# A change to a kernel

A Trainium2 kernel in raw Bass. Each change is traced through the code before it is run; then its result is given, and at the end why.

## The inputs

From the reference program:

~~~python
D_MODEL = 1024
BATCH = 1
SEQ = 256
DEPTH = 1
N_META = 16
GDN_HEADS = 8
GDN_DK = 128
GDN_DV = 128
CONV_WIDTH = 4
CHUNK = 64
ATT_HEADS = 8
ATT_KV_HEADS = 2
ATT_HD = 128
ATT_GROUP = ATT_HEADS // ATT_KV_HEADS
IDX_HEADS = 8
IDX_HD = 64
TOPK_MAX = 256
Q_BLOCK = 128
ROPE_THETA = 10000.0
D_FF = 4 * D_MODEL
EPS = 1e-6
GDN_QK_W = GDN_HEADS * GDN_DK
GDN_V_W = GDN_HEADS * GDN_DV
ATT_Q_W = ATT_HEADS * ATT_HD
ATT_KV_W = ATT_KV_HEADS * ATT_HD
SPLITS = (GDN_QK_W, GDN_QK_W, GDN_V_W, GDN_V_W, GDN_HEADS, GDN_HEADS,
          ATT_Q_W, ATT_KV_W, ATT_KV_W, IDX_HEADS * IDX_HD, IDX_HD, IDX_HEADS,
          D_MODEL, D_MODEL)
N_IN = sum(SPLITS)
DEPTH_2 = 2
HEAD_DIM = 64
MIX_HEADS = 12
MIX_WIDTH = MIX_HEADS * HEAD_DIM
MEM_HEADS = 4
MEM_WIDTH = MEM_HEADS * HEAD_DIM
MEM_LEN = 256
CONV_WIDTH_2 = 3
ROPE_DIM = HEAD_DIM // 4
ROPE_THETA_2 = 500000.0
MOBA_BLOCK = 256
MOBA_TOPK = 3
MOBA_Q_CHUNK = 16
D_FF_2 = 2816
N_EXPERTS = 8
TOP_K = 2
LN_EPS = 1e-5
def setup_inputs(seed=0):
    out = dict(first_inputs(seed))
    for name, value in second_inputs(seed + 1).items():
        if name != "x":
            out[name + "_2"] = value
    return out
def setup_inputs(seed=0):
    import zlib
    import numpy as np
    out = dict(_drawn_inputs(seed))
    spreads = {}
    factors = {'post_mlp_norm': 2.806}
    for name, (base, spread) in spreads.items():
        noise = np.random.default_rng([zlib.crc32(name.encode()), seed]).standard_normal(out[name].shape)
        drawn = base * np.exp(spread * noise) if base else spread * noise
        out[name] = jnp.asarray(drawn.astype(out[name].dtype))
    for name, factor in factors.items():
        out[name] = (out[name] * factor).astype(out[name].dtype)
    return out
~~~

## The kernel

This version passes the check below. Parts that the changes do not touch are left out, as marked.

~~~python
from contextlib import ExitStack
import numpy as np
import concourse.bass as bass
from concourse import mybir
F32 = mybir.dt.float32
F32R = mybir.dt.float32r
I32 = mybir.dt.int32
U32 = mybir.dt.uint32
ALU = mybir.AluOpType
ACT = mybir.ActivationFunctionType
AX = mybir.AxisListType.X
P = 128
NM = 16
SEQ = 256
# ... lines 15 to 84 left out
        self.now, self.passed, self.cast, self.last, self.tallied = None, {}, {}, None, None
    def stage(self, name):
        self.now = f"{self.name}_{name}"
    def did(self, *events):
        n = self.counts.total[self.now] = self.counts.total.get(self.now, 0) + 1
        self.last = (self.now, n)
        for ev in events:
            self.counts.value[ev] = (self.now, n)
        return self.sem(self.now), 1
# ... lines 94 to 100 left out
    def wait_ge(self, *events):
        for ev in events:
            name, n = self.counts.value.get(ev, (None, 0)) if isinstance(self.e, Idle) else self.counts.value[ev]
            if n > self.passed.get(name, 0):
                self.passed[name] = n
                self.e.wait_ge(self.sem(name), n)
    def wait_all(self, name):
        self.wait_ge(*[("end", name, other) for other in ("pe", "dve", "act", "pool")])
class Banks:
# ... lines 110 to 113 left out
        self.turn, self.held, self.at, self.kept = 0, {}, {}, []
    def take(self, q, *key, keep=False):
        b = self.turn
        while b in self.kept:
            b = (b + 1) % len(self.banks)
        if keep:
            self.kept.append(b)
        self.turn = (b + 1) % len(self.banks)
        if b in self.held:
            q.wait_ge(*self.read.get(self.held[b], {}))
        self.held[b] = key
        self.at[key] = b
        return self.banks[b]
    def __call__(self, *key):
        return self.banks[self.at[key]]
    def full(self, *key):
        self.kept.remove(self.at[key])
    def drop(self, key, *events):
        for ev in events:
            self.read.setdefault(key, {})[ev] = True
# ... lines 134 to 138 left out
        self.tag, self.blocks, self.at, self.slot, self.before = tag, [], {}, [], []
    def add(self, name, parts, shape):
        self.at[name] = len(self.blocks)
        self.blocks.append((parts, shape))
# ... lines 143 to 149 left out
def program(nc, A, cst, out):
    off, ncst = layout()
    ctx = ExitStack()
    with ctx:
# ... lines 154 to 165 left out
        C = sb("consts", [P, ncst])
# ... lines 167 to 173 left out
        plays, banks = emit(A, cst, out, sem, counts, off, arena, arena_r, ring, ring_r, hi_ring, C, vec, sm, posi, ix, flag, bank)
# ... lines 175 to 183 left out
        def _(e):
            pe(e)
        @block.vector
        def _(e):
            dve(e)
        @block.scalar
        def _(e):
            act(e)
        @block.gpsimd
        def _(e):
            pool(e)
        @block.sync
        def _(e):
            sp(e)
def emit(A, cst, out, sem, counts, off, arena, arena_r, ring, ring_r, hi_ring, C, vec, sm, posi, ix, flag, bank):
    def cc(name, a=0, b=None):
        o, n = off[name]
        return C[:, o + a:o + (n if b is None else b)]
# ... lines 202 to 207 left out
    def at(o, *dims, of=arena):
        n = int(np.prod(dims))
        assert o + n <= ARN, o + n
        return shaped(of[:, o:o + n], dims)
# ... lines 212 to 216 left out
    def bc(ap, n):
        return ap.unsqueeze(1).to_broadcast([P, n, P])
# ... lines 219 to 224 left out
    B = Banks([b[:, :] for b in bank])
    nX = Pair(*[shaped(ring_r[:, NRAW * BLK + 8 * T * j:NRAW * BLK + 8 * T * (j + 1)], (8, T)) for j in range(2)])
    X = Pair(nX.hi[:, :, 0:SEQ], nX.lo[:, :, 0:SEQ])
    ident, ones = cc("ident"), cc("ones")
    def source(w, k0, nk, c0, gw):
        return w[k0 * P:(k0 + nk) * P, c0:c0 + gw].rearrange("(k p) n -> p k n", p=P)
    def whole(v):
        return v
    W, WO = Weights("w"), Weights("o")
    win = A["w_in"][0]
    def weigh(name, w, c0, ncols):
        for g in range(ncols // 256):
            W.add((name, g), [(whole, source(w, 0, 8, c0 + 256 * g, 256))], (8, 256))
    def weigh_rows(name, w, KT):
        for hf in range(2):
# ... lines 240 to 254 left out
    W.blocks[0] = ([(lambda v, h=h: v[:, 4 * h:4 * h + 4, :], source(win, 4 * h, 4, C_IN["gk"], 256)) for h in range(2)], (8, 256))
# ... lines 256 to 260 left out
    for name in ("aq", "gate_a", "gate_b"):
        weigh(name, win, C_IN[name], 1024)
    weigh("wa", A["w_branch_gdn"][0], 0, 1024)
    weigh("wb", A["w_branch_dsa"][0], 0, 1024)
    weigh_rows("wo", A["w_out"][0], 8)
    for layer in range(2):
        weigh(("mk", layer), A["w_mem_kv_2"][layer], 0, 256)
        weigh(("mv", layer), A["w_mem_kv_2"][layer], 256, 256)
    weigh("mlp_up", A["w_up"][0], 0, 4096)
    weigh_rows("mlp_dn", A["w_down"][0], 32)
    weigh("uc", A["w_in_a_2"][0], 768, 768)
    weigh("uh", A["w_in_a_2"][0], 1536, 768)
    weigh(("qm", 0), A["w_in_a_2"][0], 2304, 256)
    weigh("ub", A["w_in_a_2"][0], 0, 768)
    weigh_rows(("o", 0), A["w_o_2"][0], 8)
    for j in range(11):
# ... lines 277 to 286 stand in the diff
    weigh_experts(WO)
    W.place(first_expert, NRAW, [NRAW, NRAW + 1] + [(first_expert + j) % NRAW for j in range(NRAW)])
    WO.place(0, NRAW, list(range(NBIG)))
# ... lines 290 to 293 left out
    def sp_blocks(q, of):
        for i, (parts, (k, n)) in enumerate(of.blocks):
            a = of.slot[i] * BLK
            slot = shaped(ring[:, a:a + k * n], (k, n))
            if of.before[i] is not None:
                q.wait_ge(("used", of.tag, of.before[i]))
# ... lines 300 to 309 left out
    def act_high(q, upto, of=None):
        of = of or W
        for i in range(q.cast.get(of.tag, 0), min(upto, len(of.blocks) - 1) + 1):
            m = int(np.prod(of.blocks[i][1]))
            a, b = of.slot[i] * BLK, (i % NHI) * BLK
            q.wait_ge(("in", of.tag, i))
            if i >= NHI:
                q.wait_ge(("used", of.tag, i - NHI))
            q.e.copy(hi_ring[:, b:b + m], ring[:, a:a + m]).then_inc(*q.did(("hi", of.tag, i)))
            q.cast[of.tag] = i + 1
    POOL_LOW = [W.at["aq", r] for r in range(1, 4)]
    def dve_low(q, upto, of=None):
        of = of or W
        for i in range(q.cast.get(of.tag, 0), min(upto, len(of.blocks) - 1) + 1):
            m = int(np.prod(of.blocks[i][1]))
            a, b = of.slot[i] * BLK, (i % NHI) * BLK
            q.cast[of.tag] = i + 1
            if of is W and i in POOL_LOW:
                continue
            q.wait_ge(("hi", of.tag, i))
            q.e.tensor_tensor(ring_r[:, a:a + m], ring[:, a:a + m], hi_ring[:, b:b + m].bitcast(F32), ALU.subtract).then_inc(*q.did(("lo", of.tag, i)))
# ... lines 331 to 336 left out
        q.e.matmul(ps, a[0], b[0], start=first, stop=False)
        q.e.matmul(ps, a[0], b[1], start=False, stop=False)
        return q.e.matmul(ps, a[1], b[0], start=False, stop=last)
    def pe_tiles(q, name, g, tile, x, x0, n, ready, j0=None):
# ... lines 341 to 343 left out
        for m in range(many):
# ... lines 345 to 347 left out
            for k in range(8):
                q.wait_ge(*ready(k))
                t = mm3(q, ps[:, 0:n], (w.hi[:, k, m * P:(m + 1) * P], w.lo[:, k, m * P:(m + 1) * P]),
                        (x.hi[:, k, x0:x0 + n], x.lo[:, k, x0:x0 + n]), k == 0, k == 7)
            t.then_inc(*q.did(("ps", tile, j), *([("used", W.tag, i)] if m == many - 1 else [])))
            yield j
    def pe_linear(q, name, g, tile, x, x0, n, ready, after=None):
        for j in pe_tiles(q, name, g, tile, x, x0, n, ready):
            if after is not None:
                after(j)
    def pe_opening(q, parts, x, x0, n, ready):
# ... lines 359 to 364 left out
                tiles.append((B.take(q, tile, 2 * g + m), w, m, [("ps", tile, 2 * g + m)] + ([("used", W.tag, i)] if m else [])))
        for k in range(8):
            q.wait_ge(*ready(k))
            for ps, w, m, ends in tiles:
                t = mm3(q, ps[:, 0:n], (w.hi[:, k, m * P:(m + 1) * P], w.lo[:, k, m * P:(m + 1) * P]),
                        (x.hi[:, k, x0:x0 + n], x.lo[:, k, x0:x0 + n]), k == 0, k == 7)
                if k == 7:
                    t.then_inc(*q.did(*ends))
    def pe_tokens(q, name, g, tile, x, ready, c):
        i = W.at[name, g]
        w = halves(i, W)
        q.wait_ge(("lo", W.tag, i))
        ps = B.take(q, tile, 2 * g + c)
        for k in range(8):
            q.wait_ge(*ready(k))
            t = mm3(q, ps[:, 0:256], (x.hi[:, k, c * P:(c + 1) * P], x.lo[:, k, c * P:(c + 1) * P]), (w.hi[:, k, :], w.lo[:, k, :]), k == 0, k == 7)
        t.then_inc(*q.did(("ps", tile, 2 * g + c), *([("used", W.tag, i)] if c else [])))
# ... lines 382 to 400 left out
    for key, n in VECTORS:
# ... lines 402 to 442 left out
    gains, qt = at(21304, 2, 1024), [at(20000 + SEQ * j, SEQ) for j in range(4)]
# ... lines 444 to 448 left out
    cos2, sin2 = C[:, later + 520:later + 776], C[:, later + 776:later + 1032]
    mix2 = pair_at(6656, 8, SEQ)
    kx, vx = at(10752, 6, SEQ), at(12288, 2, 12 * 65)
    memT, memin = Pair(at(4224, 8, SEQ, of=arena_r), at(20736, 8, SEQ, of=arena_r)), at(2176, 2, 1024)
    ang, kf = at(20480, SEQ), at(20736, SEQ)
    qm = at(13856, 2, SEQ)
# ... lines 455 to 461 stand in the diff
    lg, m8b, gt2, oh = at(8192, 2, 8), at(8208, 2, 8), at(8224, 2, 8), at(8240, 2, 2, 8)
    ixf, sel, ge, posm, cnt = at(8272, 2, 8), at(8288, 2, 8), at(8304, 2, 8), at(8320, 2, 8), at(8336, 8)
    lgT = at(8344, SEQ)
# ... lines 465 to 473 left out
    vx4 = vx.rearrange("p a (h d) -> p a h d", d=65)
    alpha = float(4 ** 0.25)
    def sp_first(q):
        q.e.dma_start(C[:, 0:2 * P], cst[:, 0:2 * P]).then_inc(*q.landed("in_ident", ("in", "ident")))
        q.e.dma_start(min_, A["meta_tokens"]).then_inc(*q.landed("in_meta", ("in", "meta")))
        for a in range(2):
            q.e.dma_start(xin[:, a, :], A["x"][0, a * P:(a + 1) * P, :]).then_inc(*q.landed(f"in_x{a}", ("in", "x", a)))
        q.e.dma_start(rows[0:nvec, 0, :], A["vectors"][0:nvec, :]).then_inc(*q.landed("in_vec"))
        q.e.dma_start(rows[0:96, 1, :], A["vectors"][nvec:nvec + 96, :]).then_inc(*q.landed("in_vec", ("in", "vec")))
        q.e.dma_start(wsm, A["gate_weights"].rearrange("p (k n) -> p k n", n=24)).then_inc(*q.landed("in_small", ("in", "small")))
    def sp_smalls(q):
        q.e.dma_start(dtb, A["dt_bias"].to_broadcast([P, 8])).then_inc(*q.landed("in_gate"))
        q.e.dma_start(alog, A["a_log"].to_broadcast([P, 8])).then_inc(*q.landed("in_gate", ("in", "gate")))
        q.e.dma_start(posi[:, :], A["positions_2"].to_broadcast([P, SEQ])).then_inc(*q.landed("in_pos", ("in", "pos")))
        q.e.dma_start(wr, A["w_router_2"][0].rearrange("(k p) n -> p k n", p=P)).then_inc(*q.landed("in_router", ("in", "router")))
# ... lines 489 to 499 left out
        ps = B.take(q, "stir", name)
        for _ in range(n):
            q.e.matmul(ps[:, 0:P], ident, ident, start=True, stop=True).then_inc(*q.did())
    def pe_load(q):
        q.wait_ge(("in", "ident"))
        pe_stir(q, 0, 10)
        for j, n in ((0, nvec), (1, 96)):
            q.wait_ge(("in", "vec"))
            ps = B.take(q, "rows", j)
            q.e.transpose(ps[:, 0:n], rows[0:n, j, :], cc("ident")[0:n, 0:n]).then_inc(*q.did(("ps", "rows", j)))
# ... lines 510 to 514 left out
        for k in range(8):
            q.wait_ge(("lo", "half", k // 4), ("x", "n", k))
            for m in range(2):
                t = mm3(q, tiles[m][:, 0:T], (w.hi[:, k, m * P:(m + 1) * P], w.lo[:, k, m * P:(m + 1) * P]), (nX.hi[:, k, :], nX.lo[:, k, :]), k == 0, k == 7)
                if k == 7:
                    t.then_inc(*q.did(("ps", "gk", m), *([("used", W.tag, 0)] if m else [])))
            if k < 2:
                pe_turn_token(q, k + 6)
        ps = B.take(q, "small", 0)
# ... lines 524 to 589 left out
    def pe_gate_rows(q):
        for c, t0, n in ((0, 16, P), (1, 16 + P, P), (2, 0, NM)):
            q.wait_ge(("smallT",))
            ps = B.take(q, "g3", c)
            q.e.transpose(ps[0:n, 0:24], smallT[0:24, t0:t0 + n], cc("ident")[0:24, 0:24]).then_inc(*q.did(("ps", "g3", c)))
    def pe_gate_meta(q):
        q.wait_ge(("gmb",), ("in", "const"))
        ps = B.take(q, "rep")
        q.e.matmul(ps[:, 0:16], cc("Rep")[0:NM, :], gmb[0:NM, :], start=True, stop=True).then_inc(*q.did(("ps", "rep")))
    def pe_gate_sums(q):
        q.wait_ge(("gG",), ("gB",))
        ps = B.take(q, "cum")
# ... lines 602 to 604 left out
        q.e.matmul(ps[:, 33:34], cc("OB"), gG[:, 16:17], start=True, stop=True).then_inc(*q.did(("ps", "cum")))
# ... lines 606 to 634 left out
            q.e.tensor_tensor(aT[0:n, 8 * c:8 * c + 8], ps[0:n, 8:16], dtb[0:n, :], ALU.add).then_inc(*q.did(("at", c)))
# ... lines 636 to 653 left out
    def dve_gate_meta(q):
        q.wait_ge(("ps", "rep"), ("in", "const"))
        q.e.tensor_tensor(hm[:, 0:8], B("rep")[:, 0:8], cc("hmask"), ALU.mult).then_inc(*q.did())
        q.e.tensor_tensor(hm[:, 8:16], B("rep")[:, 8:16], cc("hmask"), ALU.mult).then_inc(*q.did(("hm",)))
        B.drop(("rep",), ("hm",))
        q.wait_ge(("hm",))
        q.e.tensor_reduce(gG[:, 16:17], hm[:, 0:8], AX, ALU.add).then_inc(*q.did(("gG",)))
        q.e.tensor_reduce(gB[:, 16:17], hm[:, 8:16], AX, ALU.add).then_inc(*q.did(("gB",)))
# ... lines 662 to 689 left out
        ps = B.take(q, "decay", g[0])
# ... lines 691 to 694 left out
        ps, gl = B("decay", g[0]), slice(g[0], g[-1] + 1)
# ... lines 696 to 702 left out
        ps = B("decay", g[0])
# ... lines 704 to 709 left out
    def pool_decays(q, g):
# ... lines 711 to 713 left out
        q.e.tensor_tensor(AT[:, gl, :], dec[:, gl, :], bc(msk[1], len(g)), ALU.mult).then_inc(*q.did(("AT0", g[0])))
# ... lines 715 to 718 left out
        ps = B.take(q, "beta", g[0])
# ... lines 720 to 727 left out
    def act_channels(q, name, i):
        dst, w0, c0 = chan[name]
# ... lines 730 to 735 left out
    def act_silu(q, name, j):
        dst, _, c0 = chan[name]
        q.wait_ge(("conv", c0 + j))
        q.e.activation(dst[:, j, :], dst[:, j, :], ACT.Silu).then_inc(*q.did(("silu", name, j)))
    def dve_channels(q, name, i):
        dst, w0, c0 = chan[name]
# ... lines 742 to 786 left out
        ps = B.take(q, "kT", g[0])
# ... lines 788 to 790 left out
        ps = B.take(q, "kk", g[0])
# ... lines 792 to 809 left out
        ps = B.take(q, "vT", g[0])
# ... lines 811 to 820 left out
        ps = B.take(q, "qk", g[0])
# ... lines 822 to 827 left out
            q.e.scalar_tensor_tensor(out=dec[:, m, :], in0=B("qk", g[0])[:, x * P:(x + 1) * P], scalar=rk[:, m:m + 1], in1=dec[:, m, :], op0=ALU.mult, op1=ALU.mult).then_inc(*q.did(("att", g[0])))
# ... lines 829 to 987 left out
    def dve_substitute(q, i):
        n, c0 = 16 - i, i // 2
# ... lines 990 to 1009 left out
        ps = B.take(q, "D0", g[0])
# ... lines 1011 to 1022 left out
        ps = B.take(q, "my", b)
# ... lines 1024 to 1030 left out
        ps = B.take(q, "mDT", b)
# ... lines 1032 to 1056 left out
        ps = B.take(q, "vn16")
# ... lines 1058 to 1111 left out
        ps = B.take(q, "y", i)
# ... lines 1113 to 1118 left out
        ps = B.take(q, "DT", i)
# ... lines 1120 to 1287 left out
        ps = B.take(q, "osum")
# ... lines 1289 to 1320 left out
    def pe_rope(q, tile, d, rot, *events):
        n = d.shape[-1]
        ps = B.take(q, "rope", *tile)
        q.wait_ge(*events)
        q.e.matmul(ps[:, 0:n], rot, d, start=True, stop=True).then_inc(*q.did(("ps", "rope", *tile)))
    def pool_rope(q, tile, d, cosn):
        q.wait_ge(("ps", "rope", *tile))
        q.e.tensor_tensor(d, d, cosn, ALU.mult).then_inc(*q.did(("rcos", *tile)))
    def dve_rope_sin(q, tile, d, sinn, tmps, c, free):
        n = d.shape[-1]
        q.wait_ge(("ps", "rope", *tile), *free)
# ... lines 1332 to 1336 left out
        q.e.tensor_tensor(d, d, tmps[c % 3][:, 0:n], ALU.add).then_inc(*q.did(("roped", *tile)))
# ... lines 1338 to 1341 left out
                dve_rope_sin(q, tile, d, sinn, tmps, c, [("roped", *items[a - 3 + c][0])] if a else [])
# ... lines 1343 to 1345 left out
        for c, (k0, n) in enumerate(((0, NM), (NM, P), (NM + P, P))):
# ... lines 1347 to 1396 left out
        for c, (k0, n) in enumerate(((0, NM), (NM, P), (NM + P, P))):
# ... lines 1398 to 1411 left out
        nk = NM + P * (qt + 1)
# ... lines 1413 to 1428 left out
        q.e.tensor_tensor(scores[:, nk - P:nk], scores[:, nk - P:nk], cc("CB", P, 2 * P), ALU.add).then_inc(*q.did(("taken", qt, -1)))
# ... lines 1430 to 1437 left out
        for qt in range(2):
# ... lines 1439 to 1442 left out
            q.e.tensor_tensor(mb[:, qt, nk - P:nk], mb[:, qt, nk - P:nk], cc("CB", P, 2 * P), ALU.add).then_inc(*q.did(("mb", qt)))
# ... lines 1444 to 1476 left out
    class Heads:
# ... lines 1478 to 1489 left out
        def get(self, i):
            u, qt = self.items[i]
            return self.units[u], qt, self.units[u]["nk"](qt)
        def seen(self, i):
            return [(j, a, n) for j, (a, n) in enumerate(self.segs) if a < self.get(i)[2]]
    def pe_attention(q, H, filler=iter(())):
        nm, N = H.name, len(H.items)
        for i in range(N + 5):
            if i < N:
# ... lines 1499 to 1501 left out
                q.e.matmul(ps[:, 0:nk], u["q"][:, qt * P:(qt + 1) * P], u["k"][:, 0:nk], start=True, stop=True).then_inc(*q.did(("ps", nm, "qk", i)))
# ... lines 1503 to 1519 left out
        for _ in filler:
            pass
    def act_attention(q, H, filler=iter(())):
        nm, N = H.name, len(H.items)
        for i in range(N + 5):
            if i < N:
# ... lines 1526 to 1528 left out
                q.wait_ge(("top", nm, i))
                if i >= 4:
                    q.wait_ge(("ps", nm, "pt", i - 4))
                q.e.activation(pb[:, 0:nk], src, ACT.Exp, bias=s[:, 0:1], accum_out=s[:, 1:2]).then_inc(*q.did(("exp", nm, i)))
                if u["bias"] is None:
                    B.drop((nm, "qk", i), ("exp", nm, i))
            if 0 <= i - 3 < N:
# ... lines 1536 to 1542 left out
                full = [j for j, a, n in use if n == P]
# ... lines 1544 to 1551 left out
        for _ in filler:
            pass
    def dve_attention(q, H, filler=iter(())):
        nm, N = H.name, len(H.items)
        for i in range(N + 6):
# ... lines 1557 to 1561 left out
            if i < N:
                u, qt, nk = H.get(i)
                s, src = H.st[i % 4], B(nm, "qk", i)[:, 0:nk]
                q.wait_ge(("ps", nm, "qk", i))
                if u["bias"] is not None:
                    if i >= 3:
                        q.wait_ge(("exp", nm, i - 3))
# ... lines 1569 to 1572 left out
                q.e.tensor_reduce(s[:, 0:1], src, AX, ALU.max, negate=True).then_inc(*q.did(("top", nm, i)))
            if 0 <= i - 1 < N:
                s, pb, nk = H.st[(i - 1) % 4], H.Pb[(i - 1) % 4], H.get(i - 1)[2]
                q.wait_ge(("exp", nm, i - 1))
# ... lines 1577 to 1581 left out
        for _ in filler:
# ... lines 1583 to 1652 left out
    def sp_x_again(q):
        q.wait_all("dsa")
        q.e.dma_start(xin2, A["x"][0].rearrange("(a p) d -> p a d", p=P)).then_inc(*q.landed("in_x2", ("in", "x2")))
        sp_gain(q, "wo", "post_mix_norm", mix_gain)
    def act_keep(q, name, j, dst):
        q.wait_ge(("ps", name, j))
        q.e.copy(dst[:, j, :], B(name, j)[:, 0:SEQ]).then_inc(*q.did((name, j)))
        B.drop((name, j), (name, j))
    def dve_keep(q, name, j, dst):
        q.wait_ge(("ps", name, j))
        q.e.tensor_copy(dst[:, j, :], B(name, j)[:, 0:SEQ]).then_inc(*q.did((name, j)))
        B.drop((name, j), (name, j))
    def sp_memory(q):
        q.wait_ge(("ps", "wa", 7))
        q.e.dma_start(memin, A["mem_2"][0].rearrange("(a p) d -> p a d", p=P)).then_inc(*q.landed("in_mem", ("in", "mem")))
# ... lines 1668 to 1682 left out
    def act_memory(q, layer):
        act_keep(q, ("mk", layer), 0, kms[layer])
        act_keep(q, ("mk", layer), 1, kms[layer])
# ... lines 1686 to 1690 left out
    def row_blocks(name, KT):
        return [(hf, k0, min(4, KT - k0)) for hf in range(2) for k0 in range(0, KT, 4)]
    def row_banks(hf, c):
        return [(hf, c, p) for p in range(2)] if hf and c else [(hf, c)]
    def row_key(tile, r, c):
        hf = r // 2
        return (tile, hf, c, r % 2) if hf and c else (tile, hf, c)
# ... lines 1698 to 1730 stand in the diff
        two = [B.take(q, "turned", ln, k) for k in range(0, 8, 2)]
        for c in range(2):
            for hf in range(2):
                q.wait_ge(("z", ln, c, hf))
# ... lines 1735 to 1741 left out
    def act_weighed(q, ln, bufs, ks):
        for k in ks:
            act_split(q, X.hi[:, k, :], bufs[k % 4], ("q", ln, k), ("xhi", ln, k))
    def dve_weighed(q, ln, bufs, ks, gain, offset=None):
# ... lines 1746 to 1771 left out
    def dve_row_sum(q, name, c, sums, root):
        q.e.tensor_reduce(root[:, c:c + 1], sums[:, c, :], AX, ALU.add).then_inc(*q.did(("rowsum", name, c)))
# ... lines 1774 to 1781 left out
        for hf in range(2):
            part = slice(512 * hf, 512 * hf + 512)
            q.e.scalar_tensor_tensor(out=xr[:, c, part], in0=src[:, c, part], scalar=root[:, c:c + 1], in1=more[:, c, part], op0=ALU.mult, op1=ALU.add).then_inc(*q.did((*event, c, hf)))
    def sp_gain(q, name, key, dst):
        r = vrows[key]
        q.e.dma_start(dst, A["vectors"][r:r + 8, :].rearrange("a (o b) -> o (a b)", o=1).to_broadcast([P, 1024])).then_inc(*q.landed("in_gain", ("in", "gain", name)))
    def pe_mix(q):
        for hf in pe_rows(q, "wo", 8, "wo", mg, lambda k: [("mg", k)]):
# ... lines 1790 to 1799 left out
        for hf, k0, nk in row_blocks("wo", 8):
# ... lines 1801 to 1828 left out
        for hf, k0, nk in row_blocks("wo", 8):
# ... lines 1830 to 1882 left out
        for hf, k0, nk in row_blocks("mlp_dn", 32):
# ... lines 1884 to 1899 left out
    def dve_mlp(q):
# ... lines 1901 to 1908 left out
        for hf, k0, nk in row_blocks("mlp_dn", 32):
# ... lines 1910 to 1912 left out
            if (hf, k0) == (1, 12):
# ... lines 1914 to 1916 left out
                q.e.tensor_scalar(cos2, kf, -2.0, 1.0, ALU.mult, ALU.add).then_inc(*q.did(("cos2",)))
# ... lines 1918 to 1929 left out
    def dve_angles(q):
# ... lines 1931 to 1937 left out
        q.e.tensor_scalar(ang, ang, cc("inv2"), None, ALU.mult).then_inc(*step())
        for big in (4096.0, 1.0):
            rest, parts = two_pi * big, []
# ... lines 1941 to 1969 left out
        q.wait_ge(("ps", tile, r, c), *free)
# ... lines 1971 to 1980 left out
        for hf in range(2):
# ... lines 1982 to 1999 left out
    def sp_gains(q, ln, names, li, *free):
        q.wait_ge(*free)
        for y, key in enumerate(names):
            r = vrows[key] + 8 * li
            q.e.dma_start(gains[:, y, :], A["vectors"][r:r + 8, :].rearrange("a (o b) -> o (a b)", o=1).to_broadcast([P, 1024])).then_inc(*q.landed("in_gains", ("in", "gains", ln)))
    class Pairs:
        def __init__(self, name, units, o):
            self.name, self.units = name, units
            self.items = [(u, qt, par) for u in range(len(units)) for qt in range(2) for par in range(2)]
            self.prob = [at(o + 512 * j, 512) for j in range(3)]
            self.turn = [at(o + 1536 + 512 * j, 512) for j in range(3)]
            self.rows = [at(o + 3072 + 256 * j, 2, P) for j in range(2)]
            self.top = [at(o + 3584 + 2 * j, 2) for j in range(4)]
            self.share = [at(o + 3592 + 2 * j, 2, 1) for j in range(2)]
        def get(self, i):
            u, qt, par = self.items[i]
            return self.units[u], qt, par, 1 if self.units[u]["causal"] and qt == 0 else 2
    def pe_pairs(q, H):
        nm, N = H.name, len(H.items)
        for i in range(N + 6):
            if i < N and i % 2 == 0:
                u, qt, par, nj = H.get(i)
                both = [B.take(q, nm, "qk", i + y) for y in range(2)]
                for e in range(2):
                    q.wait_ge(*u["t"](e))
                    for y in range(2):
                        rows = slice(64 * y, 64 * y + 64)
                        t = q.e.matmul(both[y][:, e * nj * P:(e + 1) * nj * P], u["q"][rows, e, qt * P:(qt + 1) * P], u["k"][rows, e, 0:nj * P], start=True, stop=True)
                        if e:
                            t.then_inc(*q.did(("ps", nm, "qk", i + y)))
            if 0 <= i - 2 < N:
                nj = H.get(i - 2)[3]
                pb = H.prob[(i - 2) % 3]
                ps = B.take(q, nm, "pt", i - 2)
                q.wait_ge(("exp", nm, i - 2))
                for x in range(2 * nj):
                    t = q.e.transpose(ps[:, x * P:(x + 1) * P], pb[:, x * P:(x + 1) * P], ident)
                t.then_inc(*q.did(("ps", nm, "pt", i - 2)))
            if 0 <= i - 3 < N:
                u, qt, par, nj = H.get(i - 3)
                pt = H.turn[(i - 3) % 3]
                ps = B.take(q, nm, "o", i - 3)
                q.wait_ge(("pt", nm, i - 3), *u["tv"])
                for e in range(2):
                    for j in range(nj):
                        x = e * nj + j
                        t = q.e.matmul(ps[:, 65 * e:65 * e + 65], pt[:, x * P:(x + 1) * P], u["v"](j, 2 * e + par), start=(j == 0), stop=(j == nj - 1))
                t.then_inc(*q.did(("ps", nm, "o", i - 3)))
            if 0 <= i - 5 < N and (i - 5) % 2:
                n = (i - 5) // 2
                ps = B.take(q, nm, "ot", n)
                q.wait_ge(("rows", nm, i - 5), ("rows", nm, i - 6))
                for e in range(2):
                    t = q.e.transpose(ps[:, e * P:(e + 1) * P], H.rows[n % 2][:, e, :], ident)
                t.then_inc(*q.did(("ps", nm, "ot", n)))
            yield
    def act_pairs(q, H):
        nm, N = H.name, len(H.items)
        for i in range(N + 6):
            if i < N:
                nj = H.get(i)[3]
                ps, pb = B(nm, "qk", i), H.prob[i % 3]
                q.wait_ge(("top", nm, i))
                if i >= 3:
                    q.wait_ge(("ps", nm, "pt", i - 3))
                for e in range(2):
                    part = slice(e * nj * P, (e + 1) * nj * P)
                    q.e.activation(pb[:, part], ps[:, part], ACT.Exp, bias=H.top[i % 4][:, e:e + 1]).then_inc(*q.did(("exp", nm, i)))
                B.drop((nm, "qk", i), ("exp", nm, i))
            if 0 <= i - 2 < N:
                n = 2 * H.get(i - 2)[3] * P
                q.wait_ge(("ps", nm, "pt", i - 2))
                if i - 2 >= 3:
                    q.wait_ge(("ps", nm, "o", i - 5))
                q.e.copy(H.turn[(i - 2) % 3][:, 0:n], B(nm, "pt", i - 2)[:, 0:n]).then_inc(*q.did(("pt", nm, i - 2)))
                B.drop((nm, "pt", i - 2), ("pt", nm, i - 2))
            if 0 <= i - 5 < N and (i - 5) % 2:
                u, qt = H.get(i - 5)[0:2]
                n, k = (i - 5) // 2, u["k2"]
                act_split(q, mix2.hi[:, k:k + 2, qt * P:(qt + 1) * P], B(nm, "ot", n)[:, 0:SEQ].rearrange("p (e t) -> p e t", e=2), ("ps", nm, "ot", n), ("ohi", nm, n))
            yield
# ... lines 2081 to 2097 stand in the diff
                ps = B(nm, "o", i - 4)[:, 0:130].rearrange("p (e d) -> p e d", e=2)
                rs = H.share[i % 2]
                q.wait_ge(("ps", nm, "o", i - 4))
                q.e.reciprocal(rs, ps[:, :, 64:65]).then_inc(*q.did(("share", nm, i - 4)))
                q.wait_ge(("share", nm, i - 4))
                if n >= 2:
# ... lines 2104 to 2109 stand in the diff
                dve_split(q, mix2.hi[:, k:k + 2, part], mix2.lo[:, k:k + 2, part], B(nm, "ot", n)[:, 0:SEQ].rearrange("p (e t) -> p e t", e=2), ("ohi", nm, n), ("mix2", nm, k, qt))
                B.drop((nm, "ot", n), ("mix2", nm, k, qt))
            yield
    def advance(pairs, n):
        for _ in range(n):
            next(pairs, None)
    def finish(pairs):
        for _ in pairs:
            pass
    def paired(nm, k):
        return [("mix2", nm, k - k % 2, qt) for qt in range(2)]
    def memory_pairs(layer):
        return [dict(q=qm, k=kms[layer], v=lambda j, h: vms[layer][:, j, h, :], causal=False, k2=6,
                     t=lambda e: [("raw", ("qm", layer), e), (("mk", layer), e)], tv=[("mv", layer, 0), ("mv", layer, 1), ("mv1",)])]
# ... lines 2124 to 2126 left out
    def pe_layer0(q):
# ... lines 2128 to 2132 left out
        pairs = pe_pairs(q, mem0)
# ... lines 2134 to 2138 left out
    def act_scaled(q, name, j, dst):
        act_raw(q, name, j, dst[:, j, :], 0.125)
    def act_layer0(q):
# ... lines 2142 to 2151 left out
        pairs = act_pairs(q, mem0)
# ... lines 2153 to 2157 left out
        for hf, k0, nk in row_blocks(("o", 0), 8):
# ... lines 2159 to 2162 left out
    def dve_layer0(q):
# ... lines 2164 to 2180 left out
        pairs = dve_pairs(q, mem0)
# ... lines 2182 to 2191 left out
        for hf, k0, nk in row_blocks(("o", 0), 8):
# ... lines 2193 to 2223 left out
        for hf, k0, nk in row_blocks("dd", 22):
# ... lines 2225 to 2228 left out
    def dve_dense(q):
        rest = dve_both_weighed(q, "a0")
        for j in range(11):
# ... lines 2232 to 2239 left out
            if j >= 2:
                next(rest, None)
        dve_split(q, gg.hi[:, 21, :], gg.lo[:, 21, :], gtmp[21 % 4], ("gghi", 21), ("gg", 21))
        for hf, k0, nk in row_blocks("dd", 22):
            dve_low(q, W.at["dd", hf, k0] + 2)
            if k0 == 20:
                dve_rows_summed(q, "dd", hf, "b0", lambda c: [("y", "a0", c)])
        dve_weighed(q, "b0", qt, range(8), vrows["ln2_g_2"], vrows["ln2_b_2"])
        q.mark("dense")
    def pool_dense(q):
# ... lines 2250 to 2299 stand in the diff
        for k in range(8):
            q.wait_ge(("ps", "turned", "a1", k - k % 2))
            q.e.activation(yT[:, k, :], turned_part("a1", k), ACT.Identity, bias=vcol("ln1_b_2", 8 + k), scale=vcol("ln1_g_2", 8 + k)).then_inc(*q.did(("yT", "a1", k)))
            B.drop(("turned", "a1", k - k % 2), ("yT", "a1", k))
        q.mark("layer1")
    def dve_rope_two(q, items, tmps, r):
        q.wait_ge(("sin2",))
        for c in range(2):
            tile, d = items[2 * r + c]
# ... lines 2309 to 2341 stand in the diff
                dve_rows_summed(q, "o1", hf, "a1", lambda c: [("y", "b0", c)])
        for _ in dve_both_weighed(q, "a1"):
            pass
        q.mark("layer1")
    def pool_layer1(q):
# ... lines 2347 to 2356 stand in the diff
    def pe_router(q):
        q.wait_ge(("in", "router"))
        two = [B.take(q, "logits", c) for c in range(2)]
# ... lines 2360 to 2366 left out
        for c in range(2):
            ps = B.take(q, "place", c)
            t = q.e.matmul(ps[:, 0:8], cc("U"), sel[:, c, :], start=True, stop=(c == 0))
# ... lines 2370 to 2372 left out
        ps = B.take(q, "count")
# ... lines 2374 to 2383 left out
    def dve_router(q):
# ... lines 2385 to 2399 left out
        for c in range(2):
            q.wait_ge(("ixf", c))
            for r in range(2):
                q.e.tensor_scalar(oh[:, c, r, :], cc("iota8"), ixf[:, c, r:r + 1], None, ALU.is_equal).then_inc(*q.did(("oh", c)))
# ... lines 2404 to 2428 left out
        q.e.tensor_reduce(cnt[:, 0:1], B("count")[:, 0:8], AX, ALU.max).then_inc(*q.did(("most",)))
# ... lines 2430 to 2456 left out
    def dve_pick_ones(q, R, x):
# ... lines 2458 to 2460 left out
        for y in range(2):
            for c in range(2):
                q.e.tensor_scalar(pm[:, c, P * y:P * y + P], cc("iota", R.base, R.base + P), posm[:, c, x + y:x + y + 1], None, ALU.is_equal).then_inc(*q.did(("pm", R.tag, x)))
# ... lines 2464 to 2489 left out
        ps = R.banks.take(q, R.tag, "turn", x, f)
# ... lines 2491 to 2500 left out
    def pe_up(q, R, x):
        y0 = P * (x % 2)
        for j, (c0, n, nk) in enumerate(UPS):
            for side in range(2):
                ps = R.banks.take(q, R.tag, "up", x, j, side)
                for k0 in range(0, 8, nk):
# ... lines 2507 to 2512 left out
                    ends = [("ps", R.tag, "up", x, j, side), ("upped", R.tag, x)] if k == 7 else []
                    t.then_inc(*q.did(("used", R.tag, i), *ends))
            if j:
                pe_turn(q, R, x, 4 * j - 4)
    def act_up(q, R, x):
        for j, (c0, n, nk) in enumerate(UPS):
# ... lines 2519 to 2522 left out
            q.e.activation(hh[:, c0:c0 + n], R.banks(R.tag, "up", x, j, 0)[:, 0:n], ACT.Silu).then_inc(*q.did(("hsilu", R.tag, x, j)))
# ... lines 2524 to 2528 left out
        for j, (c0, n, nk) in enumerate(UPS):
# ... lines 2530 to 2537 left out
    def pe_down(q, R, x):
        ps = [R.banks.take(q, R.tag, "down", x, hf) for hf in range(2)]
        for f0 in range(0, 22, 2):
# ... lines 2541 to 2551 left out
            t.then_inc(*q.did(("used", R.tag, i), ("ps", R.tag, "down", x, 1)))
# ... lines 2553 to 2560 left out
        for hf in range(2):
# ... lines 2562 to 2568 left out
        for hf in range(2):
# ... lines 2570 to 2654 left out
        for y, key in enumerate(("ln2_g_2", "ln2_b_2")):
# ... lines 2656 to 2868 left out
~~~

## The check

Each version is built for the chip and then run in the instruction-level simulator with its race detector on. The run must end, and the outputs must be finite and agree with the reference within bounds. A version can fail by a data race, a semaphore race, a deadlock, NaN or inf, wrong values, a read of memory that it has not written, or a refusal by the build. The simulator fills memory that was never written with NaN and refuses most reads of bytes that still belong to an earlier tile.

## Change 1, to the kernel above

~~~diff
--- before.py
+++ after.py
@@ -277,10 +277,10 @@
         W.add(("dg", j), [(whole, source(A["w_gu_dense_2"][0], 0, 8, 256 * j, 256))], (8, 256))
         W.add(("du", j), [(whole, source(A["w_gu_dense_2"][0], 0, 8, 2816 + 256 * j, 256))], (8, 256))
     weigh_rows("dd", A["w_down_dense_2"][0], 22)
-    weigh("kx", A["w_kv_shared_2"], 0, 768)
-    weigh("vx", A["w_kv_shared_2"], 768, 768)
-    weigh("qx", A["w_q_b_2"][0], 0, 768)
-    weigh(("qm", 1), A["w_q_b_2"][0], 768, 256)
+    second = {"kx": (A["w_kv_shared_2"], 0), "vx": (A["w_kv_shared_2"], 768), "qx": (A["w_q_b_2"][0], 0), ("qm", 1): (A["w_q_b_2"][0], 768)}
+    for name, g in (("kx", 0), ("kx", 1), ("qx", 0), ("vx", 0), ("qx", 1), ("vx", 1), ("kx", 2), (("qm", 1), 0), ("qx", 2), ("vx", 2)):
+        w, c0 = second[name]
+        W.add((name, g), [(whole, source(w, 0, 8, c0 + 256 * g, 256))], (8, 256))
     weigh_rows(("o", 1), A["w_o_2"][1], 8)
     first_expert = len(W.blocks)
     weigh_experts(W)
@@ -455,7 +455,7 @@
     uc, zp = at(14368, 6, SEQ), at(15904, 6, SEQ + 2)
     qx = at(14368, 6, SEQ)
     rope_q = [at(15904 + SEQ * j, SEQ) for j in range(3)]
-    rope_k = [at(13856 + SEQ * j, SEQ) for j in range(3)]
+    rope_k = [at(20304 + SEQ * j, SEQ) for j in range(3)]
     gg = pair_at(6656, 22, SEQ)
     gtmp = [at(17920 + SEQ * j, SEQ) for j in range(4)]
     xt = pair_at(4096, 2, 1024)
@@ -1698,33 +1698,44 @@
     def row_part(tile, r, c):
         a = 0 if r // 2 and c else 256 * (r % 2)
         return B(*row_key(tile, r, c))[:, a:a + 256]
-    def pe_row_block(q, name, KT, tile, x, ready, hf, k0, key):
+    def pe_row_block(q, name, KT, tile, x, ready, hf, k0, key, ks=None):
         i = W.at[name, hf, k0]
         w = halves(i, W)
         nk = W.blocks[i][1][0]
         c, last = key[1], key == row_banks(hf, 1)[-1]
         part = slice(0, 512) if len(key) == 2 else slice(256 * key[2], 256 * key[2] + 256)
         q.wait_ge(("lo", W.tag, i))
-        for k in range(k0, k0 + nk):
+        for k in ks or range(k0, k0 + nk):
             q.wait_ge(*ready(k))
             t = mm3(q, B(tile, *key)[:, 0:part.stop - part.start], (x.hi[:, k, c * P:(c + 1) * P], x.lo[:, k, c * P:(c + 1) * P]),
                     (w.hi[:, k - k0, part], w.lo[:, k - k0, part]), k == 0, k == KT - 1)
-        ends = [("used", W.tag, i)] if last else []
+        ends = [("used", W.tag, i)] if last and k == k0 + nk - 1 else []
         if k0 + nk == KT:
             ends += [("ps", tile, 2 * hf + r, c) for r in ((0, 1) if len(key) == 2 else (key[2],))]
         if ends:
             t.then_inc(*q.did(*ends))
-    def pe_rows(q, name, KT, tile, x, ready):
+    def pe_rows_begun(q, name, KT, tile, x, ready):
+        keys = row_banks(0, 0) + row_banks(0, 1)
+        for key in keys:
+            B.take(q, tile, *key, keep=True)
+        for k in range(4):
+            for key in keys:
+                pe_row_block(q, name, KT, tile, x, ready, 0, 0, key, (k,))
+            yield
+        for key in keys:
+            B.full(tile, *key)
+    def pe_rows(q, name, KT, tile, x, ready, begun=False):
         starts = list(range(0, KT, 4))
         for hf in range(2):
             keys = row_banks(hf, 0) + row_banks(hf, 1)
-            for key in keys:
-                B.take(q, tile, *key)
+            if hf or not begun:
+                for key in keys:
+                    B.take(q, tile, *key)
             for k0 in starts[:-2]:
                 for key in keys:
                     pe_row_block(q, name, KT, tile, x, ready, hf, k0, key)
             for key in keys:
-                for k0 in starts[-2:]:
+                for k0 in starts[-1:] if begun and not hf else starts[-2:]:
                     pe_row_block(q, name, KT, tile, x, ready, hf, k0, key)
             yield hf
     def pe_norm(q, ln, src):
@@ -2081,17 +2092,6 @@
     def dve_pairs(q, H):
         nm, N = H.name, len(H.items)
         for i in range(N + 6):
-            if i < N:
-                u, qt, par, nj = H.get(i)
-                ps = B(nm, "qk", i)[:, 0:2 * nj * P].rearrange("p (e k) -> p e k", e=2)
-                q.wait_ge(("ps", nm, "qk", i))
-                if u["causal"]:
-                    last = ps[:, :, (nj - 1) * P:nj * P]
-                    q.e.tensor_tensor(last, last, bc(cc("CB", P, 2 * P), 2), ALU.add).then_inc(*q.did(("masked", nm, i)))
-                    q.wait_ge(("masked", nm, i))
-                if i >= 4:
-                    q.wait_ge(("exp", nm, i - 4))
-                q.e.tensor_reduce(H.top[i % 4], ps, AX, ALU.max, negate=True).then_inc(*q.did(("top", nm, i)))
             if 0 <= i - 4 < N:
                 par = H.get(i - 4)[2]
                 n = (i - 4) // 2
@@ -2104,6 +2104,17 @@
                     q.wait_ge(("ps", nm, "ot", n - 2))
                 q.e.tensor_tensor(H.rows[n % 2][:, :, 64 * par:64 * par + 64], ps[:, :, 0:64], rs.to_broadcast([P, 2, 64]), ALU.mult).then_inc(*q.did(("rows", nm, i - 4)))
                 B.drop((nm, "o", i - 4), ("rows", nm, i - 4))
+            if i < N:
+                u, qt, par, nj = H.get(i)
+                ps = B(nm, "qk", i)[:, 0:2 * nj * P].rearrange("p (e k) -> p e k", e=2)
+                q.wait_ge(("ps", nm, "qk", i))
+                if u["causal"]:
+                    last = ps[:, :, (nj - 1) * P:nj * P]
+                    q.e.tensor_tensor(last, last, bc(cc("CB", P, 2 * P), 2), ALU.add).then_inc(*q.did(("masked", nm, i)))
+                    q.wait_ge(("masked", nm, i))
+                if i >= 4:
+                    q.wait_ge(("exp", nm, i - 4))
+                q.e.tensor_reduce(H.top[i % 4], ps, AX, ALU.max, negate=True).then_inc(*q.did(("top", nm, i)))
             if 0 <= i - 5 < N and (i - 5) % 2:
                 u, qt = H.get(i - 5)[0:2]
                 n, k, part = (i - 5) // 2, u["k2"], slice(qt * P, (qt + 1) * P)
@@ -2250,50 +2261,73 @@
         q.mark("dense")
     ROPE_K = [(("kx", j), kx[:, j, :]) for j in range(6)]
     ROPE_Q = [(("qx", j), qx[:, j, :]) for j in range(6)]
-    moba = Pairs("moba", memory_pairs(1) + [
+    groups_of_heads = [
         dict(q=qx[:, k:k + 2, :], k=kx[:, k:k + 2, :], v=lambda j, h, k=k: vx4[:, j, 2 * k + h, :], causal=True, k2=k,
-             t=lambda e, k=k: [("roped", "qx", k + e), ("roped", "kx", k + e)], tv=[("vx", k), ("vx", k + 1), ("vx1",)]) for k in (0, 2, 4)], 16672)
+             t=lambda e, k=k: [("roped", "qx", k + e), ("roped", "kx", k + e)], tv=[("vx", k), ("vx", k + 1), ("vx1",)]) for k in (0, 2, 4)]
+    moba = Pairs("moba", groups_of_heads[0:2] + memory_pairs(1) + groups_of_heads[2:3], 16672)
     def xb0(k):
         return [("x", "b0", k)]
+    def pe_ropes(q, kind, r):
+        for tile, d in (ROPE_K if kind == "k" else ROPE_Q)[2 * r:2 * r + 2]:
+            pe_rope(q, tile, d, cc("R16"), tile if kind == "k" else ("raw", *tile))
+    def moba_ready(k):
+        return paired("moba", k)
     def pe_layer1(q):
+        pairs = pe_pairs(q, moba)
         pe_opening(q, [("kx", r, "kx") for r in range(2)], X, 0, SEQ, xb0)
-        pe_linear(q, "kx", 2, "kx", X, 0, SEQ, xb0)
-        for r in range(3):
-            for c in range(2):
-                pe_tokens(q, "vx", r, "vx", X, xb0, c)
-            for tile, d in ROPE_K[2 * r:2 * r + 2]:
-                pe_rope(q, tile, d, cc("R16"), tile)
-        for r in range(3):
-            pe_linear(q, "qx", r, "qx", X, 0, SEQ, xb0)
-            if r:
-                for tile, d in ROPE_Q[2 * r - 2:2 * r]:
-                    pe_rope(q, tile, d, cc("R16"), ("raw", *tile))
+        pe_linear(q, "qx", 0, "qx", X, 0, SEQ, xb0)
+        pe_ropes(q, "k", 0)
+        for c in range(2):
+            pe_tokens(q, "vx", 0, "vx", X, xb0, c)
+        pe_ropes(q, "q", 0)
+        pe_linear(q, "qx", 1, "qx", X, 0, SEQ, xb0, lambda j: advance(pairs, 2))
+        pe_ropes(q, "k", 1)
+        for c in range(2):
+            pe_tokens(q, "vx", 1, "vx", X, xb0, c)
+        pe_ropes(q, "q", 1)
+        pe_linear(q, "kx", 2, "kx", X, 0, SEQ, xb0, lambda j: advance(pairs, 2))
         pe_linear(q, ("qm", 1), 0, ("qm", 1), X, 0, SEQ, xb0)
+        pe_ropes(q, "k", 2)
+        pe_linear(q, "qx", 2, "qx", X, 0, SEQ, xb0, lambda j: advance(pairs, 2))
+        pe_tokens(q, "vx", 2, "vx", X, xb0, 0)
+        pe_ropes(q, "q", 2)
+        pe_tokens(q, "vx", 2, "vx", X, xb0, 1)
         q.mark("tokens")
-        for tile, d in ROPE_Q[4:6]:
-            pe_rope(q, tile, d, cc("R16"), ("raw", *tile))
-        finish(pe_pairs(q, moba))
-        finish(pe_rows(q, ("o", 1), 8, "o1", mix2, lambda k: paired("moba", k)))
+        advance(pairs, 2)
+        for _ in pe_rows_begun(q, ("o", 1), 8, "o1", mix2, moba_ready):
+            advance(pairs, 2)
+        finish(pairs)
+        finish(pe_rows(q, ("o", 1), 8, "o1", mix2, moba_ready, True))
         pe_norm(q, "a1", xv)
         q.mark("layer1")
     def act_layer1(q):
-        for r in range(3):
-            act_high(q, W.at["kx", r] + 2)
-            if r == 0:
-                q.wait_all("dense")
-            act_keep(q, "kx", 2 * r, kx)
-        for r in range(3):
-            act_high(q, W.at["vx", r] + 2)
-        for r in range(3):
-            act_high(q, W.at["qx", r] + 2)
-            if r == 0:
-                q.wait_ge(("roped", "kx", 5))
-            for j in (2 * r, 2 * r + 1):
-                act_scaled(q, "qx", j, qx)
+        pairs = act_pairs(q, moba)
+        act_high(q, W.at["kx", 0] + 2)
+        q.wait_all("dense")
+        act_keep(q, "kx", 0, kx)
+        act_high(q, W.at["kx", 1] + 2)
+        act_keep(q, "kx", 2, kx)
+        act_high(q, W.at["qx", 0] + 2)
+        for j in range(2):
+            act_scaled(q, "qx", j, qx)
+        act_high(q, W.at["vx", 0] + 2)
+        act_high(q, W.at["qx", 1] + 2)
+        for j in (2, 3):
+            act_scaled(q, "qx", j, qx)
+            advance(pairs, 2)
+        act_high(q, W.at["vx", 1] + 2)
+        act_high(q, W.at["kx", 2] + 2)
+        act_keep(q, "kx", 4, kx)
+        advance(pairs, 4)
         act_high(q, W.at[("qm", 1), 0] + 2)
         for j in range(2):
             act_scaled(q, ("qm", 1), j, qm)
-        finish(act_pairs(q, moba))
+        act_high(q, W.at["qx", 2] + 2)
+        for j in (4, 5):
+            act_scaled(q, "qx", j, qx)
+            advance(pairs, 2)
+        act_high(q, W.at["vx", 2] + 2)
+        finish(pairs)
         for hf, k0, nk in row_blocks(("o", 1), 8):
             act_high(q, W.at[("o", 1), hf, k0] + 2)
         act_norm_roots(q, "a1")
@@ -2309,33 +2343,47 @@
             dve_rope_sin(q, tile, d, sin2, tmps, c, [("roped", *items[2 * r - 2 + c][0])] if r else [])
         for c in range(2):
             dve_rope_add(q, *items[2 * r + c], tmps, c)
+    def dve_values(q, r):
+        for c in range(2):
+            q.wait_ge(("ps", "vx", 2 * r + c))
+            q.e.tensor_copy(vx4[:, c, 4 * r:4 * r + 4, 0:64], B("vx", 2 * r + c)[:, 0:256].rearrange("p (h d) -> p h d", d=64)).then_inc(*q.did(("vx", 2 * r + c)))
+            B.drop(("vx", 2 * r + c), ("vx", 2 * r + c))
     def dve_layer1(q):
         rest = dve_both_weighed(q, "b0")
-        for r in range(3):
-            dve_low(q, W.at["kx", r] + 2)
-            if r == 0:
-                q.wait_all("dense")
-            dve_keep(q, "kx", 2 * r + 1, kx)
-            if r:
-                next(rest)
-        for r in range(3):
-            dve_low(q, W.at["vx", r] + 2)
-            for c in range(2):
-                q.wait_ge(("ps", "vx", 2 * r + c))
-                q.e.tensor_copy(vx4[:, c, 4 * r:4 * r + 4, 0:64], B("vx", 2 * r + c)[:, 0:256].rearrange("p (h d) -> p h d", d=64)).then_inc(*q.did(("vx", 2 * r + c)))
-                B.drop(("vx", 2 * r + c), ("vx", 2 * r + c))
-            dve_rope_two(q, ROPE_K, rope_k, r)
-        for r in range(3):
-            dve_low(q, W.at["qx", r] + 2)
-            if r:
-                dve_rope_two(q, ROPE_Q, rope_q, r - 1)
-            else:
-                next(rest)
+        pairs = dve_pairs(q, moba)
+        dve_low(q, W.at["kx", 0] + 2)
+        q.wait_all("dense")
+        dve_keep(q, "kx", 1, kx)
+        dve_low(q, W.at["kx", 1] + 2)
+        dve_keep(q, "kx", 3, kx)
+        dve_low(q, W.at["qx", 0] + 2)
+        next(rest)
+        dve_rope_two(q, ROPE_K, rope_k, 0)
+        dve_low(q, W.at["vx", 0] + 2)
+        next(rest)
+        dve_values(q, 0)
+        dve_rope_two(q, ROPE_Q, rope_q, 0)
+        dve_low(q, W.at["qx", 1] + 2)
+        advance(pairs, 4)
+        dve_rope_two(q, ROPE_K, rope_k, 1)
+        dve_low(q, W.at["vx", 1] + 2)
+        dve_values(q, 1)
+        dve_rope_two(q, ROPE_Q, rope_q, 1)
+        dve_low(q, W.at["kx", 2] + 2)
+        advance(pairs, 2)
+        dve_keep(q, "kx", 5, kx)
+        advance(pairs, 2)
         dve_low(q, W.at[("qm", 1), 0] + 2)
         next(rest)
-        next(rest, None)
+        dve_rope_two(q, ROPE_K, rope_k, 2)
+        dve_low(q, W.at["qx", 2] + 2)
+        advance(pairs, 4)
+        dve_low(q, W.at["vx", 2] + 2)
+        next(rest)
+        dve_values(q, 2)
         dve_rope_two(q, ROPE_Q, rope_q, 2)
-        finish(dve_pairs(q, moba))
+        finish(rest)
+        finish(pairs)
         for hf, k0, nk in row_blocks(("o", 1), 8):
             dve_low(q, W.at[("o", 1), hf, k0] + 2)
             if k0 == 4:
@@ -2347,10 +2395,9 @@
         q.wait_all("dense")
         q.e.memset(vx4[:, :, :, 64:65], 1.0).then_inc(*q.did(("vx1",)))
         q.wait_ge(("cos2",))
-        for tile, d in ROPE_K:
-            pool_rope(q, tile, d, cos2)
-        for tile, d in ROPE_Q:
-            pool_rope(q, tile, d, cos2)
+        for r in range(3):
+            for tile, d in ROPE_K[2 * r:2 * r + 2] + ROPE_Q[2 * r:2 * r + 2]:
+                pool_rope(q, tile, d, cos2)
         q.mark("layer1")
     def ya1(k):
         return ("yT", "a1", k)
~~~

### Trace

1. The diff, hunk by hunk.
 - Weights: the blocks of `kx`, `vx`, `qx`, `("qm", 1)` are listed in a mixed order, which changes ring slots.
 - `rope_k` moves from 13856 to 20304, 768 columns.
 - `pe_row_block` gains `ks`; `pe_rows_begun` is new and keeps two banks; `pe_rows` gains `begun`.
 - `dve_pairs`: the `o` part now comes before the `qk`/`top` part.
 - `moba` units become k2 = 0, 2, memory, 4.
 - `pe_layer1`, `act_layer1`, `dve_layer1`: projections, ropes and pairs are interleaved. The ACT wait on `("roped", "kx", 5)` is dropped.
 - `pool_layer1`: the rope order becomes k, q by turn.

2. Weight order. The list is kx0, kx1, qx0, vx0, qx1, vx1, kx2, qm, qx2, vx2, then `("o", 1)`. PE uses opening kx0/kx1, qx0, vx0, qx1, vx1, kx2, qm, qx2, vx2, then o(0,0) in `pe_rows_begun` and o(0,4) after it. That is the same order, so a ring slot's `("used", ...)` wait always names an earlier PE use. Ten blocks replace 3+3+3+1, so `first_expert` does not move.

3. Space. Is `rope_k` at 20304..21072 free? The `moba` Pairs start at 16672; `share` ends at 16672+3592+4 = 20268. `gains` starts at 21304. It overlaps `qt` (20000..21024), `ang`, `kf` and `memT.lo` (20736..22784). `qt` serves the `b0` weighing inside `dve_dense`, and its ACT reader belongs to that norm; `dve_layer1` runs `q.wait_all("dense")` before its first rope. `cos2` is made from `kf` in `dve_mlp`, long before, and that same `q.wait_all("dense")` covers it. Buffers on left-out lines cannot be checked.

4. The removed ACT wait. `("roped", "kx", 5)` guarded `qm` (13856..14368) against the old `rope_k` (13856..14624), whose unused third buffer reached into `qx` (14368..15904). With the move neither overlaps. Other former tenants of `qx`'s place, such as `uc` and `gg`, end with `wait_all("dense")`, which ACT passes before `act_keep(q, "kx", 0, kx)`. `rope_q` ends at 16672, where the Pairs begin.

5. Do early pairs write over anything live? `prob`, `turn` and `rows` cover 16672..20256, over `gtmp`, the ends of `gg` and `zp` and a piece of `qt`, among others: none of these four is used after dense. `mix2` (6656..10752) overlaps `gg`, which is dense only. ACT and DVE, their writers, have both waited for dense. The remaining `rest` steps of `dve_both_weighed` now run beside the pairs; where they write is left out.

6. Trip counts. N = 16, so 22 trips. PE advances 4 (qx1), 4 (kx2), 4 (qx2), 2, then 2 after each of four yields: 22. ACT: 4+4+4, then finish. DVE: 4+2+2+4, then finish. `next(rest)` without default occurs four times, as in the passing code, and `finish(rest)` takes the tail.

7. Kept banks. After the fourth yield's advance, `pe_rows_begun` resumes and calls `B.full`. Could `finish(pairs)` then take an `o1` bank, whose readers wait for matmuls still to come? All 22 trips are spent, so `finish` runs no body and takes nothing. For hf = 0, `pe_rows` reuses `B(tile, *key)` without a take, with `starts[-1:]` = [4].

8. Accumulation. `row_banks(0, 0) + row_banks(0, 1)` is two keys in two banks. `mm3` starts only at k == 0 and never again, and no other group enters those banks. Per the Trainium skill on PSUM, a start clears bits only in its own bank, so the attention matmuls in between, in other banks, leave the sums alone. `used` for o(0,0) comes at k = 3 of the last key; with `ks=None`, k ends at `k0 + nk - 1`, so older callers still signal once.

9. Bank takes, assuming eight banks, since PE may stall on a reader. Takes 0..7: kx0-3, qx0-1, rope kx0-1. Takes 8..11: vx0, vx1, rope qx0, qx1, over kx0-3, whose keeps come first in ACT and DVE. Then qx2, qk0, qk1, qx3, qk2, qk3, pt0, pt1, o0 (12..20): their predecessors are read in rope k0, `dve_values(q, 0)`, rope q0 and `act_scaled`, all ahead of DVE's trip 0.

10. Middle. Rope kx2-3, vx2-3, rope qx2-3, kx4 are 21..27. Then qk4 (28) replaces o0, read in DVE trip 4, the trip that also waits for qk4. Is that a cycle? The moved `o` block reads o0 first, then waits for qk4, which closes it. Likewise o4 (41) over o2 is met in DVE trip 6, and pt6 (49) over o4 in trip 8 before `top` 8. PE trip 5 needs pt2 from ACT trip 4, which needs top 4, given before DVE's `dve_keep(q, "kx", 5, kx)`. PE trip 9 needs pt6 from ACT trip 8, after qx4 only.

11. End. Rope qx4-5 (63, 64) replace qk10, qk11, freed by ACT trips 10, 11. At trip 12, o9 replaces o8, read first in DVE trip 12, which follows rope q2; PE issued that rope already. The kept takes (73, 74) replace vx5 and qk12. Over the other six banks, qk14 replaces qk13, pt13 replaces o10 (DVE trip 14, before `top` 14), o12 replaces qk14 after exp 14, and pt14 replaces qk15 after exp 15. `ot7` needs rows 14 and 15 from DVE trips 18, 19, fed by o14, o15 in PE trips 17, 18. No cycle appears.

12. Begun readiness. k = 0, 1 need mix2 0 (DVE trips 6, 8); k = 2, 3 need mix2 2 (trips 10, 12). PE has issued trips 0..13 by then. `memory_pairs` at index 2 takes `("raw", ("qm", 1), e)`, made before PE trip 8. Unit 3 needs roped kx4-5 and qx4-5, both before trip 12.

13. Weight splitting. `act_high(x + 2)` waits for `used` NHI blocks back; NHI is left out. With three slots, `act_high(q, W.at["qx", 1] + 2)` waits for vx0, and `act_high(q, W.at["qx", 2] + 2)` for qm: both finish on PE before the tile ACT reads next. The lookahead of two matches the passing code. DVE's `dve_low` for o(0,0) follows ACT's `act_high` for it, reached after the qm scaling with no later DVE event needed.

14. Ropes. Pool's k, q by turn equals PE's order k0, q0, k1, q1, k2, q2 and DVE's order. With Pool in the old order, qx0 would have waited behind kx5; the new loop removes that cycle. Temporaries are guarded by the `roped` list for r > 0, with separate buffers for k and q.

15. Remaining hazards. DVE masks before `top`, and ACT's exp waits for `top`; DVE's split of `ot` waits for `ohi`, so the two engines do not meet in one bank. `H.top` still waits for exp i-4, and `rows` for ot n-2. The `tokens` mark now follows the last matmul that reads X.

16. Weighed: no printed line yields a failure. The riskiest new access is the pair of kept `o1` banks amid running attention; the 22 trips spent before `B.full`, together with `while b in self.kept`, close it. Residual doubt lies in left-out lines (NHI, the scratch of `rest`, names near 21024..21072). The forecast is a pass.

Verdict before the run: it passes the check (chance of passing: 86 in 100).

### Result

The version passed the check. It also gave the right result on a Trainium2 chip.

## Why change 1 passed

A near version deadlocked:

~~~text
DeadlockException: Deadlock detected!
simulate(): machine quiescent with 68 timeline(s) still parked — deadlock:
  core 0 I-17860: parked on SemWait { wait: SyncWait { sync_type: semaphore, id: 110, ant_name: Some("pe_layer1"), wait_mode: sem_ge_imm, wait_value: Some(29), wait_reg: None }, receive_overhead_ns: 7 }
  core 0 I-21340: parked on SemWait { wait: SyncWait { sync_type: semaphore, id: 123, ant_name: Some("dve_layer1"), wait_mode: sem_ge_imm, wait_value: Some(41), wait_reg: None }, receive_overhead_ns: 8 }
[cut]
~~~

From that version to this one:

~~~diff
--- before.py
+++ after.py
@@ -2093,15 +2093,4 @@
         nm, N = H.name, len(H.items)
         for i in range(N + 6):
-            if i < N:
-                u, qt, par, nj = H.get(i)
-                ps = B(nm, "qk", i)[:, 0:2 * nj * P].rearrange("p (e k) -> p e k", e=2)
-                q.wait_ge(("ps", nm, "qk", i))
-                if u["causal"]:
-                    last = ps[:, :, (nj - 1) * P:nj * P]
-                    q.e.tensor_tensor(last, last, bc(cc("CB", P, 2 * P), 2), ALU.add).then_inc(*q.did(("masked", nm, i)))
-                    q.wait_ge(("masked", nm, i))
-                if i >= 4:
-                    q.wait_ge(("exp", nm, i - 4))
-                q.e.tensor_reduce(H.top[i % 4], ps, AX, ALU.max, negate=True).then_inc(*q.did(("top", nm, i)))
             if 0 <= i - 4 < N:
                 par = H.get(i - 4)[2]
@@ -2116,4 +2105,15 @@
                 q.e.tensor_tensor(H.rows[n % 2][:, :, 64 * par:64 * par + 64], ps[:, :, 0:64], rs.to_broadcast([P, 2, 64]), ALU.mult).then_inc(*q.did(("rows", nm, i - 4)))
                 B.drop((nm, "o", i - 4), ("rows", nm, i - 4))
+            if i < N:
+                u, qt, par, nj = H.get(i)
+                ps = B(nm, "qk", i)[:, 0:2 * nj * P].rearrange("p (e k) -> p e k", e=2)
+                q.wait_ge(("ps", nm, "qk", i))
+                if u["causal"]:
+                    last = ps[:, :, (nj - 1) * P:nj * P]
+                    q.e.tensor_tensor(last, last, bc(cc("CB", P, 2 * P), 2), ALU.add).then_inc(*q.did(("masked", nm, i)))
+                    q.wait_ge(("masked", nm, i))
+                if i >= 4:
+                    q.wait_ge(("exp", nm, i - 4))
+                q.e.tensor_reduce(H.top[i % 4], ps, AX, ALU.max, negate=True).then_inc(*q.did(("top", nm, i)))
             if 0 <= i - 5 < N and (i - 5) % 2:
                 u, qt = H.get(i - 5)[0:2]
~~~

The tight place is PE's take of the bank for `qk` 4. Count `B.take` calls, with the first as number 0, from the start of `pe_layer1`: `o` 0 is number 20. Seven further takes follow (two k ropes, two `vx`, two q ropes, `kx` tile 4), so `qk` 4 is number 28. With eight banks it lands on `o` 0's bank, and PE waits for `("rows", nm, 0)`.

DVE gives that event in trip 4. In the near version trip 4 first ran `q.wait_ge(("ps", nm, "qk", i))` with i = 4, so each engine waited for the other.

The message fits. Counting `q.did` calls in `pe_layer1`, `kx` tile 4 is 28 and `qk` 4 is 29, the value one parked wait names. The wait on `dve_layer1` for 41 may be PE's for `rows` 0 or ACT's for `top` 4, both of which the blocked DVE trip 4 gives; that count passes through left-out lines.

The moved block reads `o` 0, which needs only PE's count 21, and drops it before waiting for `qk` 4. The rule comes from the code: `take` blocks the whole PE queue until the old tile's readers are done. In the kernel before the change PE ran the pairs unbroken, so the old order was harmless: `qk` 4 came straight after `o` 0 and could not meet its bank.

The trace in hindsight. The forecast was right, and by the real cause. Step 10 decided it: "`qk4` (28) replaces `o0`", closed by the moved `o` block, which is exactly the near version's deadlock.

Step 9 is false in "all ahead of DVE's trip 0": take 20 follows `qx` tile 2 (take 12), which ACT reads in `act_scaled`; that precedes ACT's trip 0 and nothing orders it before DVE's.

Steps 3, 5 and 13 rested on left-out lines: other buffers, where `rest` writes, and NHI. The pass settles those doubts for the simulator run, and the chip run gave the right result. The eight banks assumed in step 9 agree with the message's count of 29.

To carry over. When attention trips are interleaved with other users of a rotating set of PSUM banks, recount which tile each take displaces. Check that the reader of that tile does not first wait, on its own queue, for the tile that displaces it.
